# A change to a kernel

A Trainium2 kernel in Tile. Each change is traced through the code before it is run; then its result is given, and at the end why.

## The inputs

From the reference program:

~~~python
D_MODEL = 2048
BATCH = 1
SEQ = 256
DEPTH = 1
CTX_LEN = 256
GRID_W = 64
EPS = 1e-6
N_MOD = 6
D_MIX = D_MODEL
HY_W = D_MIX // 2
HY_GROUPS = 8
HY_ORDER = 2
HY_PROJ = (HY_ORDER + 1) * HY_W
HY_CONV = 3
HY_POS_EMB = 33
HY_FILT_H = 64
HY_TARGET = 1e-2
HY_FAST = 0.3
HY_SLOW = 1.5
SSD_W = D_MIX - HY_W
SSD_HEADDIM = 64
SSD_HEADS = SSD_W // SSD_HEADDIM
SSD_GROUPS = 2
SSD_HPG = SSD_HEADS // SSD_GROUPS
SSD_STATE = 128
SSD_CONV = 3
SSD_CHUNK = 128
SSD_XBC = SSD_W + 2 * SSD_GROUPS * SSD_STATE
SSD_DT = 2 * SSD_HEADS
PROJ_W = HY_PROJ + SSD_XBC + SSD_DT + SSD_W
D_FF = 4 * D_MODEL
kernel_name = 'hyena_ssd_parallel_prefix_dit'
_drawn_inputs = setup_inputs
def setup_inputs(seed: int = 0) -> dict:
    key = jax.random.key(seed)
    ks = jax.random.split(key, 32)
    def nrm(k, shape, scale):
        return scale * jax.random.normal(k, shape, jnp.float32)
    D = D_MODEL
    dt0 = jnp.exp(jax.random.uniform(ks[20], (DEPTH, 2, SSD_HEADS), jnp.float32, math.log(1e-3), math.log(1e-1)))
    return {
        'x': nrm(ks[0], (BATCH, SEQ, D), 1.0),
        'c': nrm(ks[1], (BATCH, D), 1.0),
        'ctx': nrm(ks[2], (BATCH, CTX_LEN, D), 1.0),
        'c_ctx': nrm(ks[3], (D,), 1.0),
        'w_ada': nrm(ks[4], (DEPTH, D, N_MOD * D), 0.5 * D ** -0.5),
        'b_ada': nrm(ks[5], (DEPTH, N_MOD * D), 0.02),
        'norm1_w': 1.0 + nrm(ks[6], (DEPTH, D), 0.05),
        'w_in': nrm(ks[7], (DEPTH, D, PROJ_W), D ** -0.5),
        'hy_conv_w': nrm(ks[8], (DEPTH, HY_CONV, HY_PROJ), HY_CONV ** -0.5),
        'hy_conv_b': nrm(ks[9], (DEPTH, HY_PROJ), 0.02),
        'filt_w1': nrm(ks[10], (DEPTH, HY_POS_EMB, HY_FILT_H), HY_POS_EMB ** -0.5),
        'filt_b1': nrm(ks[11], (DEPTH, HY_FILT_H), 0.1),
        'filt_freq': 1.0 + nrm(ks[12], (DEPTH, HY_FILT_H), 0.1),
        'filt_w2': nrm(ks[13], (DEPTH, HY_FILT_H, HY_FILT_H), HY_FILT_H ** -0.5),
        'filt_b2': nrm(ks[14], (DEPTH, HY_FILT_H), 0.1),
        'filt_w3': nrm(ks[15], (DEPTH, HY_FILT_H, HY_ORDER * 2 * HY_W), HY_FILT_H ** -0.5),
        'hy_bias': nrm(ks[16], (DEPTH, HY_ORDER, HY_W), 0.1),
        'hy_norm_w': 1.0 + nrm(ks[17], (DEPTH, HY_W), 0.05),
        'ssd_conv_w': nrm(ks[18], (DEPTH, SSD_CONV, SSD_XBC), SSD_CONV ** -0.5),
        'ssd_conv_b': nrm(ks[19], (DEPTH, SSD_XBC), 0.02),
        'dt_bias': dt0 + jnp.log(-jnp.expm1(-dt0)),
        'a_log': jnp.log(jax.random.uniform(ks[21], (DEPTH, 2, SSD_HEADS), jnp.float32, 1.0, 16.0)),
        'ssd_d': 1.0 + nrm(ks[22], (DEPTH, SSD_HEADS), 0.05),
        'ssd_norm_w': 1.0 + nrm(ks[23], (DEPTH, SSD_W), 0.05),
        'w_out': nrm(ks[24], (DEPTH, D_MIX, D), D_MIX ** -0.5),
        'norm2_w': 1.0 + nrm(ks[25], (DEPTH, D), 0.05),
        'w_mlp1': nrm(ks[26], (DEPTH, D, D_FF), D ** -0.5),
        'w_mlp2': nrm(ks[27], (DEPTH, D_FF, D), D_FF ** -0.5),
        'final_norm_w': 1.0 + nrm(ks[28], (D,), 0.05),
    }
def setup_inputs(seed=0):
    import zlib
    import numpy as np
    out = dict(_drawn_inputs(seed))
    spreads = {}
    factors = {'ctx': 6.777,
     'c_ctx': 7.991,
     'hy_conv_b': 3.814,
     'hy_norm_w': 5.451,
     'ssd_conv_b': 8.0,
     'ssd_d': 8.0,
     'ssd_norm_w': 5.447,
     'norm2_w': 4.285}
    for name, (base, spread) in spreads.items():
        noise = np.random.default_rng([zlib.crc32(name.encode()), seed]).standard_normal(out[name].shape)
        drawn = base * np.exp(spread * noise) if base else spread * noise
        out[name] = jnp.asarray(drawn.astype(out[name].dtype))
    for name, factor in factors.items():
        out[name] = (out[name] * factor).astype(out[name].dtype)
    return out
~~~

## The kernel

This version passes the check below.

~~~python
import math
import numpy as np
import concourse.bass as bass
import concourse.bacc as bacc
import concourse.tile as tile
from concourse import mybir
from concourse.bass_utils import run_bass_kernel_spmd
F32 = mybir.dt.float32
F32R = mybir.dt.float32r
AF = mybir.ActivationFunctionType
ALU = mybir.AluOpType
D = 2048
L = 256
KT = 16
EPS = 1e-6
MAGIC = 12582912.0
PC = {}
_off = 0
for _n, _w in (("bada", 96), ("n1w", 16), ("n2w", 16), ("fnw", 16), ("hcw", 72), ("hcb", 24), ("scw", 36),
               ("scb", 12), ("hyb", 16), ("hnw", 8), ("ssd", 8), ("snw", 8), ("c", 16), ("cc", 16)):
    PC[_n] = (_off, _w)
    _off += _w
NPC = _off
CS = {}
_off = 0
for _n, _w in (("ident", 128), ("ltle", 129), ("geq", 129),
               ("fc", 256), ("fs", 256), ("gc", 256), ("gs", 256), ("sel4", 4), ("sel2", 4), ("sel64", 32),
               ("strip", 63)):
    CS[_n] = (_off, _w)
    _off += _w
NCS = _off
def shape_constants():
    a = np.zeros((128, NCS), np.float64)
    def put(name, v):
        o, w = CS[name]
        a[:v.shape[0], o:o + w] = v
    i = np.arange(128)
    put("ident", np.eye(128))
    j = np.arange(129)
    put("ltle", i[:, None] < j[None, :])
    put("geq", i[:, None] >= j[None, :])
    w = 2 * np.pi * (i + 0.5) / 512
    n = 2 * i[None, :] + np.arange(2)[:, None]
    ang = n[:, :, None] * w[None, None, :]
    put("fc", np.concatenate([np.cos(ang[0]), np.cos(ang[1])], axis=1))
    put("fs", np.concatenate([np.sin(ang[0]), np.sin(ang[1])], axis=1))
    put("gc", np.concatenate([np.cos(ang[0]).T, np.cos(ang[1]).T], axis=1) / 256)
    put("gs", np.concatenate([np.sin(ang[0]).T, np.sin(ang[1]).T], axis=1) / 256)
    s4 = np.zeros((128, 4))
    for v, r in enumerate((0, 32, 1, 33)):
        s4[r, v] = 1
        s4[r + 64, v] = 1
    put("sel4", s4)
    s2 = np.zeros((128, 4))
    for j in range(4):
        s2[32 * j, j] = 1
    put("sel2", s2)
    s6 = np.zeros((128, 32))
    for r in range(64):
        s6[r, r % 32] = 1
    put("sel64", s6)
    st = np.zeros((128, 63))
    st[:, 31] = 1
    put("strip", st)
    cst = a.astype(np.float32)
    f32 = np.float32
    t = np.linspace(0.0, 1.0, L, dtype=f32)
    wv = (f32(2.0 * math.pi) * np.arange(L, dtype=f32) / f32(L)).astype(f32)
    f = np.linspace(1e-4, 15, 16, dtype=f32)
    fw = (f[None, :] * wv[:, None]).astype(f32).astype(np.float64)
    feats = np.concatenate([t[:, None], np.cos(fw), -np.sin(fw)], axis=1)
    order = np.concatenate([np.arange(0, L, 2), np.arange(1, L, 2)])
    featsT = np.ascontiguousarray(feats[order].T.astype(f32))
    dl = np.abs(np.linspace(math.log(1e-2) / 1.5, math.log(1e-2) / 0.3, 1024, dtype=f32)).astype(np.float64)
    env = np.exp(-t.astype(np.float64)[:, None] * dl[None, :])[order]
    env = np.ascontiguousarray(env.reshape(2, 128, 1024).astype(f32))
    return cst, featsT, env
NB4 = 21
TRI = {"tle": ("ltle", 1), "tge": ("geq", 0), "ugt": ("geq", 1), "ult": ("ltle", 0)}
BOOST = 400
LAG = 6
RA, RT, T2 = 2,4,6
LATE = 0
ADA = (1, 1, 0, 0)
AR = (3, 3, 3, 1, 4)
def build(tc, A, out, mark=lambda s: None):
    nc = tc.nc
    V, S, G, T = nc.vector, nc.scalar, nc.gpsimd, nc.tensor
    pools = []
    def pool(**kw):
        p = tc.tile_pool(**kw)
        pools.append(p)
        return p.__enter__()
    cn = pool(name="cn", bufs=1)
    wp = pool(name="wp", bufs=1)
    bp = pool(name="bp", bufs=1)
    tp = pool(name="tp", bufs=1)
    pp = pool(name="pp", bufs=1, space=bass.MemoryType.PSUM)
    def mk(p, name, cols, bufs, dt=F32):
        def f(d=dt):
            return p.tile([128, cols], d, name=name, tag=name, bufs=bufs)
        return f
    raw = mk(wp, "raw", 2048, 3)
    hl = mk(wp, "hl", 1024, 6, F32R)
    ra = mk(wp, "ra", 1024, RA)
    b4 = mk(bp, "b4", 1024, NB4)
    t2 = mk(tp, "t2", 512, T2)
    rt = mk(tp, "rt", 512, RT)
    t1 = mk(tp, "t1", 256, 4)
    g1 = mk(tp, "g1", 256, 3)
    psum = mk(pp, "ps", 512, 4)
    pgemm = mk(pp, "pg", 512, 3)
    pada = mk(pp, "pa", 512, 1)
    aa = mk(bp, "aa", 1024, 1)
    xc = [bp.tile([128, 1024], F32, name=f"xc{i}") for i in range(8)]
    def mm(o, l, r, start, stop):
        T.matmul(o, l, r, start=start, stop=stop)
    def split(src, cols=1024):
        h, l = hl(), hl()
        with tc.high_priority(BOOST):
            S.copy(h[:, :cols], src)
            V.tensor_sub(l[:, :cols], src, h[:, :cols])
        return h, l
    def b4split(src):
        hi, lo = b4(F32R), b4(F32R)
        S.copy(hi, src)
        V.tensor_sub(lo, src, hi)
        return hi, lo
    def sl4(tiles, i):
        return tiles[i // 4][:, 256 * (i % 4):256 * (i % 4) + 256]
    mark('parameters and constants')
    pc = cn.tile([128, NPC], F32, name="pc")
    nc.sync.dma_start(pc, A["pcols"])
    fpt = b4()
    fp = fpt[:, 0:195]
    ft = fpt[0:33, 256:512]
    nc.sync.dma_start(fp[0:33, 0:64], A["filt_w1"])
    nc.sync.dma_start(fp[0:64, 64:192], A["filt_w2"])
    nc.sync.dma_start(fp[:, 192:195], A["filtp"])
    nc.sync.dma_start(ft, A["featsT"])
    cst = cn.tile([128, NCS], F32, name="cst")
    nc.sync.dma_start(cst, A["cst"])
    rep = cn.tile([128, 64], F32, name="rep")
    nc.sync.dma_start(rep, A["rep"])
    fw3 = []
    for o in range(2):
        fw3.append(b4())
        nc.sync.dma_start(fw3[o], A["filt_w3"][o])
    env = []
    for par in range(2):
        env.append(b4())
        nc.sync.dma_start(env[par], A["env"][par])
    xq, cq = xc[0:4], xc[4:8]
    for src, tiles in (("xT", xq), ("cT", cq)):
        for q in range(4):
            nc.sync.dma_start(tiles[q], A[src][:, 1024 * q:1024 * q + 1024])
    def P(name, i, n=1):
        o = PC[name][0] + i
        return pc[:, o:o + n]
    def C(name, lo=0, hi=None):
        if name == "ones":
            return C("strip", 31, 32).broadcast_to([128, 128 if hi is None else hi])
        if name in TRI:
            name, lo = TRI[name]
            hi = lo + 128
        o, w = CS[name]
        return cst[:, o + lo:o + (w if hi is None else hi)]
    mark('silu(c), silu(c_ctx) as stat')
    csT = cn.tile([128, KT, 32], F32, name="csT")
    G.memset(csT, 0.0)
    th = cn.tile([128, 32], F32, name="th")
    hc = cn.tile([128, 32], F32, name="hc")
    V.tensor_scalar(hc, P("c", 0, 32), 0.5, None, op0=ALU.mult)
    S.activation(th, P("c", 0, 32), AF.Tanh, scale=0.5)
    for j in range(2):
        V.scalar_tensor_tensor(csT[:, :, j], th[:, 16 * j:16 * j + 16], 1.0, hc[:, 16 * j:16 * j + 16],
                               op0=ALU.add, op1=ALU.mult)
    sw = cn.tile([128, 48], F32, name="sw")
    V.tensor_scalar(sw, pc[:, PC["scw"][0]:PC["scw"][0] + 48], 0.5, None, op0=ALU.mult)
    def rstd_of(ss, rows, n):
        v, s, r = t1()[:rows], t1()[:rows], t1()[:rows]
        V.tensor_scalar(v, ss, 1.0 / n, EPS, op0=ALU.mult, op1=ALU.add)
        S.activation(s, v, AF.Sqrt)
        V.reciprocal(r, s)
        V.tensor_mul(s, v, r)
        V.tensor_mul(s, s, r)
        V.tensor_scalar(s, s, -0.5, 1.5, op0=ALU.mult, op1=ALU.add)
        V.tensor_mul(r, r, s)
        return r
    def colsum(chunks, pt):
        ps = pt()
        V.memset(ps, 0.0) if len(chunks) < 4 else None
        n = len(chunks[0])
        for i in range(n):
            for j, ch in enumerate(chunks):
                mm(ps[32 * j:32 * j + 32, :], C("ones", 0, 32), ch[i], i == 0, i == n - 1)
        return columns(ps, pt)
    def columns(ps, pt, sel="sel2"):
        ev = tp.tile([128, 512], F32, name="ev", tag="ev", bufs=1) if pt is pada else t2()
        S.copy(ev, ps)
        po = pt()[:, :16]
        for m in range(4):
            mm(po[:, 4 * m:4 * m + 4], ev[:, 128 * m:128 * m + 128], C(sel), True, True)
        return po, ev
    mark('hyena filters and their spec')
    def sine_layer(ps, bcol, o):
        n = ps.shape[0]
        u, k, r = t1()[0:n], t1()[0:n], t1()[0:n]
        V.tensor_scalar(u, ps, bcol, fp[0:n, 193:194], op0=ALU.add, op1=ALU.mult)
        V.tensor_scalar(k, u, 1.0 / (2 * math.pi), MAGIC, op0=ALU.mult, op1=ALU.add)
        V.tensor_scalar(k, k, MAGIC, None, op0=ALU.subtract)
        V.scalar_tensor_tensor(r, k, -6.28125, u, op0=ALU.mult, op1=ALU.add)
        V.scalar_tensor_tensor(r, k, -(2 * math.pi - 6.28125), r, op0=ALU.mult, op1=ALU.add)
        V.tensor_scalar(r, r, 3.1415925, -3.1415925, op0=ALU.min, op1=ALU.max)
        S.activation(o, r, AF.Sin)
    hdt = b4()
    hd1, hdS, hdD = hdt[0:64, 0:256], hdt[:, 256:512], hdt[:, 512:768]
    ps = psum()[0:64, 0:256]
    mm(ps, fp[0:33, 0:64], ft, True, True)
    sine_layer(ps, fp[0:64, 192:193], hd1)
    ps = psum()[:, 0:256]
    mm(ps, fp[0:64, 64:192], hd1, True, True)
    sine_layer(ps, fp[:, 194:195], hdS)
    V.memset(hdS[64:128, 0:1], 0.0)
    V.tensor_copy(hdD[0:64], hdS[0:64])
    V.tensor_scalar(hdD[64:128], hdS[64:128], -1.0, None, op0=ALU.mult)
    def norm_in(tiles):
        acc = None
        for q in range(4):
            sq = b4()
            S.activation(sq, tiles[q], AF.Square)
            if acc is None:
                acc = sq
            else:
                G.tensor_add(acc, acc, sq)
        ps = pgemm()[:, :256]
        for k in range(4):
            mm(ps, C("ones"), acc[:, 256 * k:256 * k + 256], k == 0, k == 3)
        r = rstd_of(ps, 128, D)
        for q in range(4):
            v = tiles[q].rearrange("p (k t) -> p k t", k=4)
            V.tensor_mul(v, v, r.unsqueeze(1).broadcast_to([128, 4, 256]))
    KP, KM, HS = {}, {}, {}
    absum = []
    for o in range(2):
        for hf in range(2):
            fsl = slice(512 * hf, 512 * hf + 512)
            hs, hd = b4(), b4()
            HS[o, hf] = (hs, hd)
            am = t2()
            absum.append([am])
            for par in range(2):
                psl = slice(512 * par, 512 * par + 512)
                tl = slice(128 * par, 128 * par + 128)
                for dst, w in ((hs, hdS), (hd, hdD)):
                    ps = psum()
                    mm(ps, w[:, tl], fw3[o][:, fsl], True, True)
                    V.tensor_mul(dst[:, psl], ps, env[par][:, fsl])
                a, b = t2(), am if par == 0 else t2()
                S.activation(a, hs[:, psl], AF.Abs)
                S.activation(b, hd[:, psl], AF.Abs)
                V.tensor_tensor(b, a, b, op=ALU.max)
                if par == 1:
                    G.tensor_add(am, am, b)
        norm_in((xq, cq)[o])
    hyr = t2()
    nc.sync.dma_start(hyr, A["hyrow"])
    rn = cn.tile([128, 16], F32, name="rn")
    po, rows = colsum(absum, psum)
    V.scalar_tensor_tensor(rows, rows, EPS, hyr, op0=ALU.add, op1=ALU.mult)
    V.tensor_scalar(rn, po.rearrange("p (m j) -> p j m", j=4), EPS, None, op0=ALU.add)
    V.reciprocal(rn, rn)
    for o in range(2):
        for hf in range(2):
            kp, km = b4(), b4()
            KP[o, hf], KM[o, hf] = kp, km
            j = 2 * o + hf
            for half, (src, F) in enumerate(zip(HS[o, hf], ("fc", "fs"))):
                pe, po = psum(), psum()
                mm(pe, C(F, 0, 128), src[:, 0:512], True, half == 1)
                if half == 0:
                    mm(pe, C("sel2", j, j + 1).broadcast_to([128, 128]), rows, False, True)
                mm(po, C(F, 128, 256), src[:, 512:1024], True, True)
                e = t2()
                S.copy(e, po)
                V.tensor_add(kp[:, 512 * half:512 * half + 512], pe, e)
                V.tensor_sub(km[:, 512 * half:512 * half + 512], pe, e)
    mark('modulation, h, and the proje')
    modL = cn.tile([128, 2, KT], F32, name="modL")
    modC = cn.tile([128, 2, KT], F32, name="modC")
    hL_ = []
    NS = 10
    dacc = t2()[0:64]
    dw = t2()
    nc.sync.dma_start(dw, A["wD"])
    ut = {}
    def unit_acc(u):
        if u not in ut:
            if u < 4:
                ut[u] = xc[4 * (u // 2)][:, 512 * (u % 2):512 * (u % 2) + 512]
            elif u in (6, 7):
                if u == 6:
                    ut["b"] = b4()
                ut[u] = ut["b"][:, 512 * (u - 6):512 * (u - 6) + 512]
            else:
                ut[u] = rt()
        return ut[u]
    def ada_first(q):
        pa = pada()
        for k2 in range(8):
            w = raw()
            with tc.high_priority(BOOST if q else 0):
                nc.sync.dma_start(w, A["ada1"][q, k2])
                for k in range(2):
                    kt = 2 * k2 + k
                    for ch in range(2):
                        j = 2 * k + ch
                        mm(pa[32 * j:32 * j + 32, :], csT[:, kt, :],
                           w[:, 1024 * k + 512 * ch:1024 * k + 512 * ch + 512], k2 == 0, k2 == 7)
            yield pa
    nxt = ada_first(0)
    for q in range(4):
        for pa in nxt:
            pass
        nxt = ada_first(q + 1) if q < 3 else iter(())
        po, _ = columns(pa, pada, "sel4")
        sl = slice(4 * q, 4 * q + 4)
        pv = po.rearrange("p (m v) -> p v m", v=4)
        for v, mod in ((2, modC), (0, modL)):
            V.tensor_add(mod[:, 0, sl], pv[:, v], P("bada", 4 * q, 4))
            V.tensor_add(mod[:, 1, sl], pv[:, v + 1], P("bada", 16 + 4 * q, 4))
            V.scalar_tensor_tensor(mod[:, 1, sl], mod[:, 1, sl], 1.0, P("n1w", 4 * q, 4), op0=ALU.add, op1=ALU.mult)
        hq = {}
        for nm, tiles, mod in (("C", cq, modC), ("L", xq, modL)):
            x = tiles[q]
            for k in range(4):
                kt = 4 * q + k
                xs = x[:, 256 * k:256 * k + 256]
                V.tensor_scalar(xs, xs, mod[:, 1, kt:kt + 1], mod[:, 0, kt:kt + 1], op0=ALU.mult, op1=ALU.add)
            hq[nm] = b4split(x)
        hL_.append(hq["L"])
        dh = hl()[:, 0:512].rearrange("p (k c) -> p k c", k=4)
        G.memset(dh.bitcast(F32), 0.0)
        dv = dw[:, 128 * q:128 * q + 128].rearrange("p (k c) -> p k c", k=4)
        S.copy(dh[:, :, 0:32], dv)
        V.tensor_sub(dh[:, :, 32:64], dv, dh[:, :, 0:32])
        ps = pgemm()
        for ci, nm in enumerate("CL"):
            hi, lo = hq[nm]
            o = ps[:, 256 * ci:256 * ci + 256]
            for k in range(4):
                rs = slice(256 * k, 256 * k + 256)
                mm(o, dh[:, k], hi[:, rs], k == 0, False)
                mm(o, dh[:, k], lo[:, rs], False, k == 3)
        if q == 0:
            S.copy(dacc, ps[0:64])
        else:
            V.tensor_add(dacc, ps[0:64], dacc)
        for g in range(5):
            w = ra()
            nc.sync.dma_start(w, A["wS"][q][:, 1024 * g:1024 * g + 1024])
            wh, wl = split(w)
            for uu in range(2):
                u = 2 * g + uu
                ps = pgemm()
                for ci, nm in enumerate("CL"):
                    hi, lo = hq[nm]
                    o = ps[:, 256 * ci:256 * ci + 256]
                    for k in range(4):
                        ws = slice(512 * uu + 128 * k, 512 * uu + 128 * k + 128)
                        rs = slice(256 * k, 256 * k + 256)
                        mm(o, wh[:, ws], hi[:, rs], k == 0, False)
                        mm(o, wh[:, ws], lo[:, rs], False, False)
                        mm(o, wl[:, ws], hi[:, rs], False, k == 3)
                if q == 0:
                    S.copy(unit_acc(u), ps)
                else:
                    V.tensor_add(unit_acc(u), ps, unit_acc(u))
            for _ in range(2):
                pa = next(nxt, None) or pa
    mark('a raw tile of 16 blocks of w')
    def gemm16(dram, blocks):
        w = raw()
        with tc.high_priority(BOOST):
            nc.sync.dma_start(w, dram)
        for hf in range(2):
            wh, wl = split(w[:, 1024 * hf:1024 * hf + 1024])
            for i in range(8):
                o, (hi, lo), st, sp = blocks[8 * hf + i]
                ws = slice(128 * i, 128 * i + 128)
                mm(o, wh[:, ws], hi, st, False)
                mm(o, wh[:, ws], lo, False, False)
                mm(o, wl[:, ws], hi, False, sp)
    def part(parts, k):
        hi, lo = parts[k // 4]
        s = slice(256 * (k % 4), 256 * (k % 4) + 256)
        return hi[:, s], lo[:, s]
    def unit(dram, parts):
        ps = pgemm()[:, :256]
        gemm16(dram, [(ps, part(parts, k), k == 0, k == 15) for k in range(16)])
        return ps
    mark('the other modulation vectors')
    modR = cn.tile([128, 4, KT], F32, name="modR")
    def finish(v, po, j0, nj):
        d = modR[:, v].rearrange("p (j m) -> p j m", j=4)[:, j0:j0 + nj]
        V.tensor_add(d, po.rearrange("p (m j) -> p j m", j=4)[:, 0:nj],
                     P("bada", 32 + 16 * v, 16).rearrange("p (j m) -> p j m", j=4)[:, j0:j0 + nj])
        if v == 2:
            V.scalar_tensor_tensor(d, d, 1.0, P("n2w", 0, 16).rearrange("p (j m) -> p j m", j=4)[:, j0:j0 + nj],
                                   op0=ALU.add, op1=ALU.mult)
    def ada_vector(v, E):
        for h in range(2):
            acc = aa()
            for kt in range(KT):
                w = ra()
                nc.sync.dma_start(w, A["ada2"][v, kt][:, 1024 * h:1024 * h + 1024])
                c = csT[:, kt, 0:1]
                if kt == 0:
                    E.tensor_scalar(acc, w, c, None, op0=ALU.mult)
                else:
                    E.scalar_tensor_tensor(acc, w, c, acc, op0=ALU.mult, op1=ALU.add)
                yield
            late.append((v, h, acc))
            yield
    def ada_tensor(v):
        ps = pada()
        for kt in range(KT):
            for h in range(2):
                w = ra()
                nc.sync.dma_start(w, A["ada2"][v, kt][:, 1024 * h:1024 * h + 1024])
                for j in range(2):
                    jj = 2 * h + j
                    mm(ps[32 * jj:32 * jj + 32, :], csT[:, kt, :], w[:, 512 * j:512 * j + 512], kt == 0, kt == 15)
                yield
        finish(v, columns(ps, pada)[0], 0, 4)
    late = []
    def flush():
        for v, h, acc in late:
            finish(v, colsum([[acc[:, 0:512]], [acc[:, 512:1024]]], pada)[0], 2 * h, 2)
        late.clear()
    def ada_all():
        for v, e in enumerate(ADA):
            n = 0
            for _ in ada_tensor(v) if e == 1 else ada_vector(v, G if e == 2 else V):
                n += 1
                if n % 17 == LAG:
                    flush()
                yield
    ada_it = ada_all()
    def ada(n):
        p = tc.cur_priority
        tc.cur_priority = p + LATE
        for _ in range(n):
            next(ada_it, None)
        tc.cur_priority = p
    mark('centred convolution of three')
    def taps(y, src, w0, w2, rw):
        a = y.rearrange("p (r t) -> p r t", t=rw)
        b = src.rearrange("p (r t) -> p r t", t=rw)
        V.scalar_tensor_tensor(a[:, :, 1:], b[:, :, :rw - 1], w0, a[:, :, 1:], op0=ALU.mult, op1=ALU.add)
        V.scalar_tensor_tensor(a[:, :, :rw - 1], b[:, :, 1:], w2, a[:, :, :rw - 1], op0=ALU.mult, op1=ALU.add)
    def conv_silu(u, acc, o=None):
        y, tt = t2(), t2()
        S.activation(y, acc, AF.Identity, bias=sw[:, 36 + u:37 + u], scale=sw[:, 12 + u:13 + u])
        w0, w2 = sw[:, u:u + 1], sw[:, 24 + u:25 + u]
        taps(y[:, :256], acc[:, :256], w0, w2, 256)
        taps(y[:, 256:], acc[:, 256:], w0, w2, 64)
        S.activation(tt, y, AF.Tanh)
        o = y if o is None else o
        V.scalar_tensor_tensor(o, tt, 1.0, y, op0=ALU.add, op1=ALU.mult)
        return o
    mark('dt of all four chunks, token')
    dtt = cn.tile([128, 4, 32], F32, name="dtt")
    da = cn.tile([128, 4, 32], F32, name="da")
    neg = cn.tile([128, 32], F32, name="neg")
    S.activation(neg, rep[:, 32:64], AF.Exp)
    ps = psum()[:, :128]
    for c in range(4):
        mm(ps[:, 32 * c:32 * c + 32], dacc[:, 128 * c:128 * c + 128], C("sel64")[0:64], True, True)
    spt = [t2(), t2()]
    v, e, s, u2 = [spt[0][:, 128 * i:128 * i + 128] for i in range(4)]
    pl = spt[1][:, 0:128]
    V.tensor_add(v.rearrange("p (c h) -> p c h", c=4), ps.rearrange("p (c h) -> p c h", c=4),
                 rep[:, 0:32].unsqueeze(1).broadcast_to([128, 4, 32]))
    S.activation(e, v, AF.Abs)
    S.activation(e, e, AF.Exp, scale=-1.0)
    V.tensor_scalar(s, e, 2.0, None, op0=ALU.add)
    V.reciprocal(s, s)
    V.tensor_mul(s, s, e)
    V.tensor_mul(u2, s, s)
    V.tensor_scalar(pl, u2, 2.0 / 17, 2.0 / 15, op0=ALU.mult, op1=ALU.add)
    for n in (13, 11, 9, 7, 5, 3, 1):
        V.tensor_mul(pl, pl, u2)
        V.tensor_scalar(pl, pl, 2.0 / n, None, op0=ALU.add)
    V.tensor_mul(pl, pl, s)
    dtf = dtt.rearrange("p c h -> p (c h)")
    V.scalar_tensor_tensor(dtf, v, 0.0, pl, op0=ALU.max, op1=ALU.add)
    V.scalar_tensor_tensor(da, dtt, -1.0, neg.unsqueeze(1).broadcast_to([128, 4, 32]), op0=ALU.mult, op1=ALU.mult)
    mark('decays: exp of sums of da, e')
    ps = psum()[:, :192]
    f, b = slice(0, 16), slice(16, 32)
    def dsum(col, n, terms):
        for i, (m, r) in enumerate(terms):
            mm(ps[:, col:col + n], C(m), r, i == 0, i == len(terms) - 1)
    dsum(0, 32, [("tle", da[:, 2:4, f])])
    dsum(32, 32, [("tge", da[:, 2:4, b])])
    dsum(64, 16, [("ugt", da[:, 2, f])])
    dsum(80, 16, [("ugt", da[:, 0, f]), ("ones", da[:, 1, f])])
    dsum(96, 16, [("ugt", da[:, 1, f])])
    dsum(112, 16, [("ult", da[:, 0, b])])
    dsum(128, 16, [("ult", da[:, 1, b]), ("ones", da[:, 0, b])])
    dsum(144, 16, [("ult", da[:, 3, b])])
    dsum(160, 16, [("ones", da[:, 2, f])])
    dsum(176, 16, [("ones", da[:, 3, b])])
    ex = cn.tile([128, 192], F32, name="ex")
    S.activation(ex, ps, AF.Exp)
    wst = cn.tile([128, 6, 16], F32, name="wst")
    V.tensor_mul(wst[:, 0], ex[:, 64:80], dtt[:, 2, f])
    V.tensor_mul(wst[:, 1:3], ex[:, 80:112].rearrange("p (c h) -> p c h", c=2), dtt[:, 0:2, f])
    V.tensor_mul(wst[:, 3:5], ex[:, 112:144].rearrange("p (c h) -> p c h", c=2), dtt[:, 0:2, b])
    V.tensor_mul(wst[:, 5], ex[:, 144:160], dtt[:, 3, b])
    mark('B of both streams, C of the ')
    BT = [b4(), b4()]
    for g in range(2):
        bt = conv_silu(8 + g, unit_acc(8 + g), BT[g][:, 0:512])
        ps = psum()
        for c in range(4):
            T.transpose(ps[:, 128 * c:128 * c + 128], bt[:, 128 * c:128 * c + 128], C("ident"))
        S.copy(BT[g][:, 512:1024], ps)
    CT = [BT[g][:, 0:256] for g in range(2)]
    for g in range(2):
        ps = unit(A["wL"][g], hL_)
        u = 10 + g
        y, tt = g1(), g1()
        S.activation(y, ps, AF.Identity, bias=sw[:, 36 + u:37 + u], scale=sw[:, 12 + u:13 + u])
        taps(y, ps, sw[:, u:u + 1], sw[:, 24 + u:25 + u], 64)
        S.activation(tt, y, AF.Tanh)
        V.scalar_tensor_tensor(CT[g], tt, 1.0, y, op0=ALU.add, op1=ALU.mult)
        ada(AR[0])
    CBf, CBb = [cn.tile([128, 512], F32, name=f"CB{i}") for i in range(2)]
    ps = psum()
    for c in range(2):
        for g in range(2):
            mm(ps[:, 256 * c + 128 * g:256 * c + 128 * g + 128],
               BT[g][:, 256 + 128 * c:384 + 128 * c], CT[g][:, 128 * c:128 * c + 128], True, True)
    pv = ps.rearrange("p (x l) -> p x l", x=4)
    for dst, m in ((CBf, "tle"), (CBb, "tge")):
        V.tensor_mul(dst.rearrange("p (x l) -> p x l", x=4), pv, C(m).unsqueeze(1).broadcast_to([128, 4, 128]))
    CBv = [x.rearrange("p (c g l) -> p c g l", c=2, g=2) for x in (CBf, CBb)]
    mark('the scan, two heads at a tim')
    yS = [xc[0], xc[4]]
    def scan_unit(i):
        g = i // 4
        h2 = slice(2 * i, 2 * i + 2)
        xs = conv_silu(i, unit_acc(i))
        E = []
        for d in range(2):
            R = rt()
            with tc.high_priority(BOOST):
              G.tensor_tensor(R.rearrange("p (c h l) -> p c h l", c=2, h=2),
                            C("tle" if d == 0 else "tge").unsqueeze(1).unsqueeze(1).broadcast_to([128, 2, 2, 128]),
                            da[:, 2:4, 16 * d + 2 * i:16 * d + 2 * i + 2].unsqueeze(3).broadcast_to([128, 2, 2, 128]),
                            op=ALU.mult)
            ps = psum()
            mm(ps, C("ugt" if d == 0 else "ult"), R, True, True)
            S.activation(R, ps, AF.Exp)
            for c in range(2):
                for h in range(2):
                    hs = slice(256 * c + 128 * h, 256 * c + 128 * h + 128)
                    dc = 16 * d + 2 * i + h
                    V.scalar_tensor_tensor(R[:, hs], R[:, hs], dtt[:, 2 + c, dc:dc + 1], CBv[d][:, c, g],
                                           op0=ALU.mult, op1=ALU.mult)
            E.append(R)
        V.tensor_add(E[0], E[0], E[1])
        Gt = E[0]
        pt = psum()
        for n, c in enumerate((2, 0, 1, 3)):
            T.transpose(pt[:, 128 * n:128 * n + 128], xs[:, 128 * c:128 * c + 128], C("ident"))
        xt = t1()
        S.copy(xt.rearrange("p (c f) -> p c f", c=2),
               pt.rearrange("p (c f) -> p c f", c=4)[:, 0::3])
        xw = [t2(), t2()]
        for d in range(2):
            V.tensor_mul(xw[d][:, 0:384].rearrange("p (c h f) -> p c h f", c=3, h=2),
                         pt[:, 128 * d:128 * d + 384].rearrange("p (c h f) -> p c h f", c=3, h=2),
                         wst[:, 3 * d:3 * d + 3, h2].unsqueeze(3).broadcast_to([128, 3, 2, 64]))
        pS = psum()
        Bt = BT[g][:, 512:1024]
        def st(col, terms):
            for n, (c, w) in enumerate(terms):
                mm(pS[:, col:col + 128], Bt[:, 128 * c:128 * c + 128], w, n == 0, n == len(terms) - 1)
        st(0, [(0, xw[0][:, 128:256]), (1, xw[0][:, 256:384])])
        st(384, [(0, xw[1][:, 0:128]), (1, xw[1][:, 128:256])])
        st(256, [(2, xw[0][:, 0:128])])
        st(128, [(3, xw[1][:, 256:384])])
        Sx = t2()
        pS2 = pS.rearrange("p (c f) -> p c f", c=4)
        S.copy(Sx.rearrange("p (c f) -> p c f", c=4)[:, 0::3], pS2[:, 0::3])
        for d, (src, add) in enumerate(((0, 256), (384, 128))):
            for h in range(2):
                o = slice(add + 64 * h, add + 64 * h + 64)
                V.scalar_tensor_tensor(Sx[:, o], Sx[:, src + 64 * h:src + 64 * h + 64],
                                       ex[:, 160 + 16 * d + 2 * i + h:161 + 16 * d + 2 * i + h], pS[:, o],
                                       op0=ALU.mult, op1=ALU.add)
        po = psum()
        yo = t2()
        for c in range(2):
            mm(po[:, 256 * c:256 * c + 256], CT[g][:, 128 * c:128 * c + 128], Sx[:, 256 * c:256 * c + 256], True, True)
            V.tensor_mul(yo[:, 256 * c:256 * c + 256].rearrange("p (d h f) -> p d h f", d=2, h=2),
                         po[:, 256 * c:256 * c + 256].rearrange("p (d h f) -> p d h f", d=2, h=2),
                         ex[:, 0:64].rearrange("p (d c h) -> p d c h", d=2, c=2)[:, :, c, h2]
                         .unsqueeze(3).broadcast_to([128, 2, 2, 64]))
        yp = psum()
        for c in range(2):
            o = yp[:, 128 * c:128 * c + 128]
            for d in range(2):
                mm(o, yo[:, 256 * c + 128 * d:256 * c + 128 * d + 128], C("ident"), d == 0, False)
            for h in range(2):
                mm(o[64 * h:64 * h + 64], xt[:, 128 * c + 64 * h:128 * c + 64 * h + 64],
                   Gt[:, 256 * c + 128 * h:256 * c + 128 * h + 128], False, True)
        V.scalar_tensor_tensor(sl4(yS, i), xs[:, 256:512], P("ssd", i), yp[:, 0:256], op0=ALU.mult, op1=ALU.add)
    def hy_unit(j, dst):
        ps = unit(A["wL"][2 + j], hL_)
        S.activation(dst, ps, AF.Identity, bias=P("hcb", j), scale=P("hcw", 24 + j))
        taps(dst, ps, P("hcw", j), P("hcw", 48 + j), 64)
    vT, x1, x2 = [xc[1], xc[5]], [xc[2], xc[6]], [xc[3], xc[7]]
    for i in range(8):
        scan_unit(i)
        for n in (2 * i, 2 * i + 1):
            hy_unit(n, sl4(vT if n < 8 else x1, n % 8))
            ada(AR[1])
    mark('long convolution of one orde')
    def long_conv(o, z, gate, filler):
        for hf in range(2):
            zt = b4()
            for par in range(2):
                ps = psum()
                for i in range(4):
                    T.transpose(ps[:, 128 * i:128 * i + 128],
                                z[hf].rearrange("p (k t r) -> p k t r", k=4, r=2)[:, i, :, par], C("ident"))
                S.copy(zt[:, 512 * par:512 * par + 512], ps)
            ZP, ZM = b4(), b4()
            for h, F in enumerate(("fc", "fs")):
                pe, po = psum(), psum()
                mm(pe, C(F, 0, 128), zt[:, 0:512], True, True)
                mm(po, C(F, 128, 256), zt[:, 512:1024], True, True)
                e = t2()
                S.copy(e, po)
                sl = slice(512 * h, 512 * h + 512)
                V.tensor_add(ZP[:, sl], pe, e)
                V.tensor_sub(ZM[:, sl], pe, e)
            filler()
            res = []
            for Z, K in ((ZP, KP[o, hf]), (ZM, KM[o, hf])):
                a, m = b4(), t2()
                V.tensor_mul(a[:, 0:512], Z[:, 0:512], K[:, 0:512])
                V.tensor_mul(m, Z[:, 512:1024], K[:, 512:1024])
                V.tensor_sub(a[:, 0:512], a[:, 0:512], m)
                m = t2()
                V.tensor_mul(a[:, 512:1024], Z[:, 0:512], K[:, 512:1024])
                V.tensor_mul(m, Z[:, 512:1024], K[:, 0:512])
                V.tensor_add(a[:, 512:1024], a[:, 512:1024], m)
                res.append(a)
            pev, pod = ZP, ZM
            V.tensor_add(pev, res[0], res[1])
            V.tensor_sub(pod, res[0], res[1])
            for i2 in range(2):
                ps = psum()
                for ii in range(2):
                    i = 2 * i2 + ii
                    for par, src in enumerate((pev, pod)):
                        oo = ps[:, 256 * ii + 128 * par:256 * ii + 128 * par + 128]
                        mm(oo, src[:, 128 * i:128 * i + 128], C("gc", 128 * par, 128 * par + 128), True, False)
                        mm(oo, src[:, 512 + 128 * i:512 + 128 * i + 128], C("gs", 128 * par, 128 * par + 128), False, True)
                for ii in range(2):
                    i = 4 * hf + 2 * i2 + ii
                    gv = sl4(gate, i).rearrange("p (t r) -> p r t", r=2)
                    V.scalar_tensor_tensor(gv, ps[:, 256 * ii:256 * ii + 256].rearrange("p (r t) -> p r t", r=2),
                                           rn[:, 8 * o + i:8 * o + i + 1], gv, op0=ALU.mult, op1=ALU.mult)
            filler()
    def fill_x2():
        for _ in range(2):
            n = next(x2_it)
            hy_unit(16 + n, sl4(x2, n))
            ada(AR[2])
    x2_it = iter(range(8))
    long_conv(0, vT, x1, fill_x2)
    mark('gate, norm and split of the ')
    ySp = []
    z_it = iter(range(8))
    pz = []
    def z_unit():
        i = next(z_it)
        ps = unit(A["wL"][26 + i], hL_)
        tt, sq = g1(), g1()
        S.activation(tt, ps, AF.Tanh, scale=0.5)
        V.scalar_tensor_tensor(tt, tt, 1.0, ps, op0=ALU.add, op1=ALU.mult)
        yl = sl4(yS, i)
        V.scalar_tensor_tensor(yl, tt, 0.5, yl, op0=ALU.mult, op1=ALU.mult)
        S.activation(sq, yl, AF.Square)
        if i % 4 == 0:
            pz.append(pada()[:, :256])
        mm(pz[-1], C("ones"), sq, i % 4 == 0, i % 4 == 3)
        if i % 4 == 3:
            r = rstd_of(pz[-1], 128, 512)
            for k in range(i - 3, i + 1):
                V.scalar_tensor_tensor(sl4(yS, k), sl4(yS, k), P("snw", k), r, op0=ALU.mult, op1=ALU.mult)
            ySp.append(b4split(yS[i // 4]))
    def fill_z():
        z_unit()
        z_unit()
    long_conv(1, x1, x2, fill_z)
    mark('output projection and gated ')
    xr = []
    def wo_tile(phase, j, parts):
        pss = pgemm()
        if phase == 0 and j % 2 == 0:
            xr.append(b4())
            nc.sync.dma_start(xr[-1], A["xT"][:, 512 * j:512 * j + 1024])
        gemm16(A["wO"][phase, j], [(pss[:, 256 * (n // 8):256 * (n // 8) + 256], part(parts, n % 8), n % 8 == 0,
                                    n % 8 == 7) for n in range(16)])
        for n in range(2):
            i = 2 * j + n
            xl = sl4(xr, i)
            V.scalar_tensor_tensor(xl, pss[:, 256 * n:256 * n + 256], modR[:, 0, i:i + 1], xl, op0=ALU.mult, op1=ALU.add)
            if phase == 1:
                sumsq(i)
    ss = cn.tile([128, 256], F32, name="ss")
    def sumsq(i):
        if i == 0:
            S.activation(ss, sl4(xr, i), AF.Square)
        else:
            sq = g1()
            S.activation(sq, sl4(xr, i), AF.Square)
            V.tensor_add(ss, ss, sq)
    mark('norm and split of the long c')
    pn = pada()[0:32, 0:256]
    for i in range(8):
        sq = t1()
        S.activation(sq, sl4(x2, i), AF.Square)
        mm(pn, C("strip", 31 - i, 63 - i), sq, i == 0, i == 7)
    rh = rstd_of(pn, 32, 128)
    yHp = []
    for hf in range(2):
        for i4 in range(4):
            i = 4 * hf + i4
            ps = psum()[:, :256]
            mm(ps, C("ident", i, i + 1)[0:32].broadcast_to([32, 128]), rh, True, True)
            V.scalar_tensor_tensor(sl4(x2, i), sl4(x2, i), P("hnw", i), ps, op0=ALU.mult, op1=ALU.mult)
        yHp.append(b4split(x2[hf]))
    for phase in range(2):
        for j in range(8):
            wo_tile(phase, j, (ySp, yHp)[phase])
            ada(AR[3])
    ada(AR[4])
    flush()
    def rstd_all():
        ps = psum()[:, :256]
        mm(ps, C("ones"), ss, True, True)
        return rstd_of(ps, 128, D)
    r = rstd_all()
    h2 = []
    for q in range(4):
        h = b4()
        for k in range(4):
            i = 4 * q + k
            hv = h[:, 256 * k:256 * k + 256]
            V.scalar_tensor_tensor(hv, sl4(xr, i), modR[:, 2, i:i + 1], r, op0=ALU.mult, op1=ALU.mult)
            S.activation(hv, hv, AF.Identity, bias=modR[:, 1, i:i + 1])
        h2.append(b4split(h))
    mark('MLP, 2048 hidden channels at')
    hid = {}
    def up(blk):
        for q in range(4):
            h = b4()
            for k in range(4):
                u = 4 * q + k
                ps = unit(A["w1"][16 * blk + u], h2)
                hv = h[:, 256 * k:256 * k + 256]
                S.activation(hv, ps, AF.Relu)
                V.tensor_mul(hv, hv, hv)
                ada(2)
            hid[blk, q] = b4split(h)
    def down(blk):
        parts = [hid[blk, q] for q in range(4)]
        for i in range(16):
            ps = unit(A["w2"][16 * blk + i], parts)
            xl = sl4(xr, i)
            V.scalar_tensor_tensor(xl, ps, modR[:, 3, i:i + 1], xl, op0=ALU.mult, op1=ALU.add)
            if blk == 3:
                sumsq(i)
    for blk in range(4):
        up(blk)
        if blk == 0:
            ada(200)
            flush()
        down(blk)
    r = rstd_all()
    ov = out.rearrange("(k p) t -> p k t", p=128)
    for q in range(4):
        for k in range(4):
            i = 4 * q + k
            xl = sl4(xr, i)
            V.scalar_tensor_tensor(xl, xl, P("fnw", i), r, op0=ALU.mult, op1=ALU.mult)
        nc.sync.dma_start(ov[:, 4 * q:4 * q + 4, :], xr[q].rearrange("p (k t) -> p k t", k=4))
    for p in reversed(pools):
        p.__exit__(None, None, None)
def pack(inp):
    a = {k: np.asarray(v) for k, v in inp.items()}
    def col(v):
        return v.reshape(-1, 128).T
    def tok(x):
        return np.ascontiguousarray(x.T.reshape(16, 128, 256).transpose(1, 0, 2).reshape(128, 4096))
    def rep64(v):
        return np.broadcast_to(v[:, None], (v.shape[0], 64)).reshape(-1)
    r = {}
    r["xT"] = tok(a["x"][0])
    r["cT"] = tok(a["ctx"][0])
    cols = [col(a["b_ada"][0]), col(a["norm1_w"][0]), col(a["norm2_w"][0]), col(a["final_norm_w"]),
            col(a["hy_conv_w"][0].reshape(-1)), col(a["hy_conv_b"][0]), col(a["ssd_conv_w"][0].reshape(-1)),
            col(a["ssd_conv_b"][0]), col(a["hy_bias"][0].reshape(-1)), col(a["hy_norm_w"][0]),
            col(rep64(a["ssd_d"][0])), col(a["ssd_norm_w"][0]), col(a["c"][0]), col(a["c_ctx"])]
    r["pcols"] = np.ascontiguousarray(np.concatenate(cols, axis=1))
    rp = np.concatenate([a["dt_bias"][0].reshape(-1), a["a_log"][0].reshape(-1)])
    r["rep"] = np.ascontiguousarray(np.broadcast_to(rp[None, :], (128, 64)))
    r["cst"], r["featsT"], r["env"] = shape_constants()
    r["filt_w1"] = np.ascontiguousarray(a["filt_w1"][0])
    r["filt_w2"] = np.ascontiguousarray(np.concatenate([a["filt_w2"][0], a["filt_w2"][0]], axis=1))
    fpc = np.stack([a["filt_b1"][0], a["filt_freq"][0], a["filt_b2"][0]], axis=1)
    r["filtp"] = np.ascontiguousarray(np.concatenate([fpc, fpc], axis=0))
    r["filt_w3"] = np.ascontiguousarray(a["filt_w3"][0].reshape(64, 2, 2, 1024).transpose(1, 2, 0, 3).reshape(2, 128, 1024))
    r["hyrow"] = np.ascontiguousarray(np.broadcast_to(
        a["hy_bias"][0].reshape(4, 1, 512), (4, 32, 512)).reshape(128, 512))
    wa = a["w_ada"][0]
    r["ada1"] = np.ascontiguousarray(
        wa[:, :4096].reshape(8, 2, 128, 2, 4, 512).transpose(4, 0, 2, 1, 3, 5).reshape(4, 8, 128, 2048))
    r["ada2"] = np.ascontiguousarray(wa[:, 4096:].reshape(16, 128, 4, 2048).transpose(2, 0, 1, 3))
    wi = a["w_in"][0]
    w4 = wi[:, 3072:4352].reshape(4, 4, 128, 10, 128).transpose(0, 2, 3, 1, 4).reshape(4, 128, 5120)
    r["wS"] = np.ascontiguousarray(w4)
    r["wD"] = np.ascontiguousarray(wi[:, 4608:4640].reshape(16, 128, 32).transpose(1, 0, 2).reshape(128, 512))
    def units(w):
        k, n = w.shape
        return w.reshape(k // 128, 128, n // 128, 128).transpose(2, 1, 0, 3).reshape(n // 128, 128, k)
    r["wL"] = np.ascontiguousarray(np.concatenate(
        [units(wi[:, 4352:4608]), units(wi[:, 0:3072]), units(wi[:, 4640:5664])], axis=0))
    wo = a["w_out"][0]
    r["wO"] = np.ascontiguousarray(np.stack(
        [units(wo[lo:lo + 1024]).reshape(8, 2, 128, 1024).transpose(0, 2, 1, 3).reshape(8, 128, 2048)
         for lo in (1024, 0)]))
    r["w1"] = np.ascontiguousarray(units(a["w_mlp1"][0]))
    w2 = a["w_mlp2"][0]
    r["w2"] = np.ascontiguousarray(np.concatenate([units(w2[2048 * b:2048 * b + 2048]) for b in range(4)], axis=0))
    return r
def program(arrays, mark=None):
    nc = bacc.Bacc("TRN2", target_bir_lowering=False, num_devices=1,
                   dynamic_dma_scratch_size=1024)
    aps = {}
    for name, v in arrays.items():
        aps[name] = nc.dram_tensor(f"in_{name}_dram", v.shape, mybir.dt.from_np(v.dtype), kind="ExternalInput").ap()
    out = nc.dram_tensor("out_0_dram", (D, L), F32, kind="ExternalOutput").ap()
    with tile.TileContext(nc) as tc:
        build(tc, aps, out, *([] if mark is None else [lambda s: mark(nc, s)]))
    return nc
def kernel(**inputs):
    arrays = pack(inputs)
    nc = program(arrays)
    r = run_bass_kernel_spmd(nc, [{f"in_{k}_dram": v for k, v in arrays.items()}], core_ids=[0])
    y = r.results[0]["out_0_dram"]
    return np.ascontiguousarray(y.T).reshape(1, L, D)
~~~

## The check

Each version is built for the chip and then run in the instruction-level simulator with its race detector on. The run must end, and the outputs must be finite and agree with the reference within bounds. A version can fail by a data race, a semaphore race, a deadlock, NaN or inf, wrong values, a read of memory that it has not written, or a refusal by the build. The simulator fills memory that was never written with NaN and refuses most reads of bytes that still belong to an earlier tile. Tile gives a tile its slot at its first write; tiles of one tag take their slots in the order in which the code first writes them, while other ready work may be reordered; a deadlock over slots is found when the kernel is built. The race detector takes semaphore waits and drains, with what follows from them, as order. Queue order serves between TensorE's matmuls and transposes, except in the row-tile case below; on another engine it does not order a compute instruction's write after an earlier compute instruction's read, whatever the distance. It also counts as data races, when nothing orders them, two engines on one PSUM bank and 32-partition quadrant, reads included; two matmuls from different row tiles of one tiling mode into one bank and quadrant; and two Pool instructions in which different Q7 cores both read or both write the same 16 partitions, the cores being counted from each operand's start partition. A wait on an engine's compute instruction covers its earlier compute instructions. Most reads of SBUF or PSUM bytes last written under another tensor's name are refused, padding included.

## Change 1, to the kernel above

~~~diff
--- before.py
+++ after.py
@@ -75,7 +75,7 @@
     env = np.exp(-t.astype(np.float64)[:, None] * dl[None, :])[order]
     env = np.ascontiguousarray(env.reshape(2, 128, 1024).astype(f32))
     return cst, featsT, env
-NB4 = 21
+NB4 = 19
 TRI = {"tle": ("ltle", 1), "tge": ("geq", 0), "ugt": ("geq", 1), "ult": ("ltle", 0)}
 BOOST = 400
 LAG = 6
@@ -111,7 +111,7 @@
     psum = mk(pp, "ps", 512, 4)
     pgemm = mk(pp, "pg", 512, 3)
     pada = mk(pp, "pa", 512, 1)
-    aa = mk(bp, "aa", 1024, 1)
+    aa = mk(bp, "aa", 1024, 2)
     xc = [bp.tile([128, 1024], F32, name=f"xc{i}") for i in range(8)]
     def mm(o, l, r, start, stop):
         T.matmul(o, l, r, start=start, stop=stop)
@@ -650,20 +650,18 @@
                 V.tensor_add(ZP[:, sl], pe, e)
                 V.tensor_sub(ZM[:, sl], pe, e)
             filler()
-            res = []
             for Z, K in ((ZP, KP[o, hf]), (ZM, KM[o, hf])):
-                a, m = b4(), t2()
-                V.tensor_mul(a[:, 0:512], Z[:, 0:512], K[:, 0:512])
-                V.tensor_mul(m, Z[:, 512:1024], K[:, 512:1024])
-                V.tensor_sub(a[:, 0:512], a[:, 0:512], m)
-                m = t2()
-                V.tensor_mul(a[:, 512:1024], Z[:, 0:512], K[:, 512:1024])
-                V.tensor_mul(m, Z[:, 512:1024], K[:, 0:512])
-                V.tensor_add(a[:, 512:1024], a[:, 512:1024], m)
-                res.append(a)
-            pev, pod = ZP, ZM
-            V.tensor_add(pev, res[0], res[1])
-            V.tensor_sub(pod, res[0], res[1])
+                zr, zs, kr, kt = Z[:, 0:512], Z[:, 512:1024], K[:, 0:512], K[:, 512:1024]
+                m1, m2, m3 = t2(), t2(), t2()
+                V.tensor_mul(m1, zs, kt)
+                V.tensor_mul(m2, zr, kt)
+                V.tensor_mul(m3, zr, kr)
+                V.tensor_sub(zr, m3, m1)
+                V.tensor_mul(m3, zs, kr)
+                V.tensor_add(zs, m3, m2)
+            pev, pod = b4(), ZM
+            V.tensor_add(pev, ZP, ZM)
+            V.tensor_sub(pod, ZP, ZM)
             for i2 in range(2):
                 ps = psum()
                 for ii in range(2):
~~~

### Trace

**Step 1. The diff, hunk by hunk.**
- `NB4 = 21` becomes `19`. The SBUF tag `b4` (4096 bytes per partition per slot) loses two slots.
- `aa = mk(bp, "aa", 1024, 1)` becomes `2`. The tag `aa` gains one 4096-byte slot, used by `ada_vector`.
- In `long_conv`, the `res` list with its two `b4` tiles goes. Three `t2` tiles `m1, m2, m3` take the products, `ZP` and `ZM` are overwritten in place, `pev` becomes a fresh `b4()` and `pod` stays `ZM`. No PSUM tag changes, and no semaphore is written by hand.

**Step 2. Space.** Two `b4` slots leave (8192 bytes) and one `aa` slot arrives (4096 bytes), so the total falls by 4096 bytes per partition. The passing kernel fitted, so this one fits.

**Step 3. Is the rewritten complex product still right?** Old: real part `Zr*Kr - Zs*Kt`, imaginary part `Zr*Kt + Zs*Kr`.
- New: `m1 = zs*kt`, `m2 = zr*kt`, `m3 = zr*kr`, then `zr = m3 - m1`.
- `zr` is read last by `V.tensor_mul(m3, zr, kr)`, before its overwrite.
- Then `m3 = zs*kr` and `zs = m3 + m2`. `zs` is also read last before its overwrite.

The values match. Next, `V.tensor_add(pev, ZP, ZM)` goes to a new tile, and `V.tensor_sub(pod, ZP, ZM)` writes `ZM` elementwise over its own input. The sum was taken first, so nothing is lost.

**Step 4. Order and legality there.** All these instructions are on VectorE with SBUF operands of 512 or 1024 fp32 columns from partition 0, so no inputs start in different quadrants. The Trainium skill's VectorE page warns that the pipeline drain does not make a same-engine read after write safe. Here every operand is a pool tile, so Tile tracks the read and write pairs and emits the waits. In-place two-input ops have no two-port mode on that page, so the split-half overlap hazard does not arise. The `t2` tag has 6 slots, and each trip needs 3, with nothing holding them beyond it. This place closes.

**Step 5. Does `aa` with two slots change anything?** `ADA = (1, 1, 0, 0)` sends v=2 and v=3 to `ada_vector` on `V`. Each `acc` is released after `flush` reads it through `colsum`. A second slot only loosens the wait, and the `aa` tag is separate from `b4`, so it does not lend space to it.

**Step 6. `b4` count, early part.** Are 19 slots enough before the projections?
- Filters: `fw3[1]` 1, `env` 2, `hdt` 1, `HS` 8, plus `norm_in` accumulator and one square: 14.
- Spectra: `KP` and `KM` end as 8 live tiles while `HS` drains.
- Projection at q=3: K tiles 8, `ut["b"]` 1, `hL_` of q=0..2 6, C split 2, L split 2: 19. The C split of q=2 is released by work that does not need q=3. This fits exactly.
- `BT`: 8 + 8 + 1 + 2 = 19, with the last C split gone. It also fits exactly.

**Step 7. `b4` count in `long_conv`.** On the first trip the live set is K 8, `hL_` 8, then `zt`, `ZP`, `ZM`: 19, `ut["b"]` and `BT` having ended with scan 7. `pev` is first written after the last reads of `zt` and of `KP[0,0]`, `KM[0,0]`, so slots are free. At hf=1: K 6, `hL_` 8, old `ZM` and `pev` 2, new `zt`, `ZP`, `ZM` 3: 19. The last trip of order 1 has K 2, `hL_` 8, `ySp` 2 and the local tiles, under 19. The old code would have needed 20 here (16 + `ZP`, `ZM`, two `res`), which the rewrite removes.

**Step 8. `b4` count in the output projection.** `ySp` 4, `yHp` 4, `xr` 4: 12. Then building `h2`: `xr` 4, up to 8 split tiles, one `h`: 13 once the earlier parts are read. This fits.

**Step 9. `b4` count in the MLP.** Was the old 21 set by this place rather than by `long_conv`? Trace `up(0)`:
- Live on entry: `xr` 4 (read and written by `down` and the final output) and `h2` 8 (read by `up` of blocks 0 to 3): 12.
- q=0: `h`, then `hi, lo = b4(F32R), b4(F32R)`, peak 15. `h` is then released, leaving 14.
- q=1: peak 17, leaving 16.
- q=2: `h` makes 17, hi 18, lo 19. `h` released leaves 18.
- q=3: `h` takes slot 19. `S.copy(hi, src)` in `b4split` is the first write of `hi` and needs a 20th slot; `lo` needs a 21st.

The F32R tiles share the tag, because `mk` always passes `tag=name`. So the need is 4 + 8 + 6 + 1 + 2 = 21, exactly the old `NB4`.

**Step 10. Can some slot come free while `hi` waits?**
- `h` is read by `V.tensor_sub(lo, src, hi)`, which needs `hi`.
- `hid[0, 0..2]` are read by all 16 units of `down(0)`. Each unit runs k=0..15 into one `pgemm` bank, k=12..15 reading `hid[0, 3]`, the missing tile. With 3 `pg` slots, not all 16 units can read the earlier parts first.
- `h2` is read again by `up(1)`, after `down(0)`; its tiles of `hid[1, ...]` come later in the tag's order.
- `xr` is needed until the final DMA.

No release can precede the allocation, so the circle is closed. It follows from counts alone, on every ordering.

**Step 11. Weighing.** The arithmetic, the in-place writes and the `aa` change hold. The cut to 19 suits the reworked `long_conv` but leaves the first MLP block two slots short. That shortage is certain and is met when slots are assigned at build, before any value is computed. The pools fit in SBUF, so it is a slot deadlock rather than an out-of-space refusal. The forecast is that the build finds a deadlock at the split of q=3 in `up(0)`.

Verdict before the run: it deadlocks (chance of passing: 3 in 100).

### Result

The version deadlocked.

~~~text
DeadlockException: Deadlock detected!
Tile b4_7750 (needed by I-7752, InstTensorCopy from kernel.py::126) is waiting for a slot of tag 'b4' (without tag= or offset=, a tile's tag is its name) of pool 'bp' (bufs=19); all of that tag's slots are held by b4_5477, b4_5607, b4_5735, b4_5865, b4_6608, b4_6609, b4_6621, b4_6622, b4_6634, b4_6635, b4_6647, b4_6648, b4_6921, b4_6922, b4_7194, b4_7195, b4_7477, b4_7478, b4_7481.
Tile hl_7952 (needed by I-7954, InstTensorCopy from kernel.py::121) is waiting for a slot of tag 'hl' (without tag= or offset=, a tile's tag is its name) of pool 'wp' (bufs=6); all of that tag's slots are held by hl_7800, hl_7801, hl_7860, hl_7861, hl_7920, hl_7921.
Tile raw_8130 (needed by I-8131, InstDMACopy from kernel.py::385) is waiting for a slot of tag 'raw' (without tag= or offset=, a tile's tag is its name) of pool 'wp' (bufs=3); all of that tag's slots are held by raw_7950, raw_8010, raw_8070.
If the tiles on a line above must be live at the same time, raise bufs= for their tag or give some of them another tag.
  line 865, in kernel: nc = program(arrays)
  line 860, in program: with tile.TileContext(nc) as tc:
~~~

## Trying a fix

Steps 9 and 10 found it: `b4_7750`, the `hi` of q=3 in `up(0)`, waits while 19 `b4` slots hold `xr` 4, `h2` 8, `hid` 6, `h` 1. Demand must fall by two; moving `xr` into finished `vT` and `x1` frees four and keeps `NB4 = 19`.

~~~diff
--- before.py
+++ after.py
@@ -714,5 +714,5 @@
         pss = pgemm()
         if phase == 0 and j % 2 == 0:
-            xr.append(b4())
+            xr.append((vT + x1)[j // 2])
             nc.sync.dma_start(xr[-1], A["xT"][:, 512 * j:512 * j + 1024])
         gemm16(A["wO"][phase, j], [(pss[:, 256 * (n // 8):256 * (n // 8) + 256], part(parts, n % 8), n % 8 == 0,
~~~

The peak in `up(0)` becomes `h2` 8, `hid` 8 and `h` 1, so 17 of 19 slots, and no space is added. The new risk is overwriting live data: `vT` is last read in the first `long_conv`, `x1` in the second, both before `wo_tile` in code order, and Tile makes the loads wait. `yS` and `x2` use other `xc` tiles. A fault hidden after the first MLP block remains possible but unlikely. Chance of passing: 92 in 100.

The patched version passed the check.

The run confirms that the patched version builds and agrees with the reference in the simulator; it was not run on a chip. The patch cures the fault for the check: the residual needs no `b4` slot, and both new `bufs` values stay. That `aa` gains anything from its second slot is not proven, since no run tested that hunk alone.

## Why change 1 failed

A tag's tiles that must be live together have to fit its `bufs`. The rule comes from the slot allocation described with the check, and the build's refusal bears it out. Before the change, `NB4 = 21` protected these lines, because it equalled the need of the first MLP block with the residual in `b4`. The larger `aa` does not bear on it, since its slots serve another tag.

On a chip. The build stops while the instructions are being ordered, so no program exists and nothing reaches a chip.

The trace in hindsight. Step 9 decided it, with step 10 closing every release path; both hold.

One statement in step 7 is false: "The old code would have needed 20 here". `zt` is free by the first `res` tile, and `KP[0,0]` can be released after the first product's last read, before the second `res` tile is written. The old code could therefore go on with 19: 7 K tiles, 8 `hL_`, `ZP`, `ZM` and two `res`. The verdict did not rest on it.

The failing build also settles the counts of steps 6 to 8 as far as they ask whether 19 slots are enough, since allocation went past those places. The patched version keeps the rewritten product and passes, which supports step 3.

To carry over. When a change frees tiles in one phase and lowers that tag's `bufs`, recount the live tiles of every phase that uses the tag, earlier or later, including both outputs and the source of a split where they are live together. Here the MLP, not the edited convolution, set the number.
